# Start-up reordering: input loads in halves on one queue, gain scaling by half, and the first means moved inside the first matmul sweep

A Trainium2 kernel in raw Bass, reviewed for correctness before it was run.

## The reference

~~~python
import jax, jax.numpy as jnp
from jax import lax
import numpy as np
D_MODEL = 1024
BATCH = 1
SEQ = 1024
DEPTH = 2
DEC_BATCH = 8
DEC_SEQ = 4
PAST_LEN = 4096
PAGE_SIZE = 128
N_HEADS = 8
NOPE_DIM = 64
ROPE_DIM = 32
V_DIM = 64
Q_LORA = 256
KV_LORA = 128
MLA_WIDTH = N_HEADS * V_DIM
GM_GROUPS = 8
GM_HEAD_DIM = 64
GM_WIDTH = GM_GROUPS * GM_HEAD_DIM
CHUNK = 128
IN_WIDTH = Q_LORA + KV_LORA + ROPE_DIM + 2 * GM_WIDTH
D_FF = 4 * D_MODEL
ROPE_THETA = 10000.0
EPS = 1e-6
Q_BLOCK = 128
ATTN_SCALE = (NOPE_DIM + ROPE_DIM) ** -0.5
NEG_INF = -1e30
kernel_name = "hybrid_mla_chunk_gmlp_decode_step"
def rmsnorm(x, g):
    xf = x.astype(jnp.float32)
    y = xf * lax.rsqrt(jnp.mean(xf * xf, axis=-1, keepdims=True) + EPS)
    return (y * g.astype(jnp.float32)).astype(x.dtype)
def rope(x, pos):
    half = ROPE_DIM // 2
    freqs = ROPE_THETA ** (-jnp.arange(half, dtype=jnp.float32) / half)
    ang = pos.astype(jnp.float32)[:, None] * freqs[None, :]
    cos = jnp.cos(ang)[None, :, None, :]
    sin = jnp.sin(ang)[None, :, None, :]
    x1 = x[..., :half].astype(jnp.float32)
    x2 = x[..., half:].astype(jnp.float32)
    out = jnp.concatenate([x1 * cos - x2 * sin, x2 * cos + x1 * sin], axis=-1)
    return out.astype(x.dtype)
def project(h, pos, w_in, q_norm, w_uq, kv_norm, w_uk, v_norm):
    z = jnp.einsum('btd,de->bte', h, w_in)
    s1 = Q_LORA
    s2 = s1 + KV_LORA
    s3 = s2 + ROPE_DIM
    s4 = s3 + GM_WIDTH
    q_lat, c_kv, k_pe, u, v = jnp.split(z, [s1, s2, s3, s4], axis=-1)
    q = jnp.einsum('btr,rhe->bthe', rmsnorm(q_lat, q_norm), w_uq)
    q_nope, q_pe = q[..., :NOPE_DIM], q[..., NOPE_DIM:]
    q_pe = rope(q_pe, pos)
    q_abs = jnp.einsum('bthn,chn->bthc', q_nope, w_uk)
    c_kv = rmsnorm(c_kv, kv_norm)
    k_pe = rope(k_pe[:, :, None, :], pos)[:, :, 0, :]
    v = rmsnorm(v, v_norm)
    return q_abs, q_pe, c_kv, k_pe, u, v
def latent_attention(q_abs, q_pe, c_kv, k_pe, q_pos, k_pos, w_uv):
    s = (jnp.einsum('bqhc,bkc->bhqk', q_abs, c_kv, preferred_element_type=jnp.float32)
         + jnp.einsum('bqhr,bkr->bhqk', q_pe, k_pe, preferred_element_type=jnp.float32)) * ATTN_SCALE
    mask = k_pos[None, :] <= q_pos[:, None]
    s = jnp.where(mask[None, None], s, NEG_INF)
    p = jax.nn.softmax(s, axis=-1).astype(c_kv.dtype)
    o_lat = jnp.einsum('bhqk,bkc->bqhc', p, c_kv)
    o = jnp.einsum('bqhc,chv->bqhv', o_lat, w_uv)
    return o.reshape(o.shape[0], o.shape[1], MLA_WIDTH)
def prompt_attention(q_abs, q_pe, c_kv, k_pe, w_uv):
    B, T = q_abs.shape[0], q_abs.shape[1]
    nb = T // Q_BLOCK
    qa = q_abs.reshape(B, nb, Q_BLOCK, N_HEADS, KV_LORA).transpose(1, 0, 2, 3, 4)
    qp = q_pe.reshape(B, nb, Q_BLOCK, N_HEADS, ROPE_DIM).transpose(1, 0, 2, 3, 4)
    k_pos = jnp.arange(T, dtype=jnp.int32)
    def one_block(args):
        qa_b, qp_b, i = args
        q_pos = i * Q_BLOCK + jnp.arange(Q_BLOCK, dtype=jnp.int32)
        return latent_attention(qa_b, qp_b, c_kv, k_pe, q_pos, k_pos, w_uv)
    o = lax.map(one_block, (qa, qp, jnp.arange(nb, dtype=jnp.int32)))
    return o.transpose(1, 0, 2, 3).reshape(B, T, MLA_WIDTH)
def chunk_gating(u, v, w_s, b_s):
    B, T = u.shape[0], u.shape[1]
    n_chunks = -(-T // CHUNK)
    pad = n_chunks * CHUNK - T
    vp = jnp.pad(v, ((0, 0), (0, pad), (0, 0))).reshape(B, n_chunks, CHUNK, GM_GROUPS, GM_HEAD_DIM)
    w = w_s * jnp.tril(jnp.ones((CHUNK, CHUNK), dtype=w_s.dtype))
    mixed = jnp.einsum('gij,bnjgd->bnigd', w, vp) + b_s.T[None, None, :, :, None]
    mixed = mixed.reshape(B, n_chunks * CHUNK, GM_WIDTH)[:, :T]
    return u * mixed
def trunk_layer(x, pos, attend, nm_pre, nm_post, w_in, q_norm, w_uq, kv_norm, w_uk, w_uv,
                v_norm, w_s, b_s, w_out, nf_pre, nf_post, w_up, w_down):
    h = rmsnorm(x, nm_pre)
    q_abs, q_pe, c_kv, k_pe, u, v = project(h, pos, w_in, q_norm, w_uq, kv_norm, w_uk, v_norm)
    a_out = attend(q_abs, q_pe, c_kv, k_pe, w_uv)
    g_out = chunk_gating(u, v, w_s, b_s)
    mix = jnp.einsum('bte,ed->btd', jnp.concatenate([a_out, g_out], axis=-1), w_out)
    x = x + rmsnorm(mix, nm_post)
    hf = jnp.einsum('btd,df->btf', rmsnorm(x, nf_pre), w_up)
    f = jnp.einsum('btf,fd->btd', jnp.square(jax.nn.relu(hf)), w_down)
    x = x + rmsnorm(f, nf_post)
    return x, c_kv, k_pe, v
def setup_inputs(seed: int = 0) -> dict:
    key = jax.random.key(seed)
    ks = jax.random.split(key, 24)
    n_pages = PAST_LEN // PAGE_SIZE
    n_phys = (DEC_BATCH * n_pages * 5) // 4
    f32 = jnp.float32
    def nrm(k, shape, scale=1.0):
        return jax.random.normal(k, shape, f32) * scale
    def gain(k, shape):
        return 1.0 + 0.1 * jax.random.normal(k, shape, f32)
    page_table = jax.random.permutation(ks[4], n_phys)[:DEC_BATCH * n_pages]
    page_table = page_table.reshape(DEC_BATCH, n_pages).astype(jnp.int32)
    return {
        "x_prompt": nrm(ks[0], (BATCH, SEQ, D_MODEL)),
        "x_sample": nrm(ks[1], (DEC_BATCH, DEC_SEQ, D_MODEL)),
        "cache_kv_latent": nrm(ks[2], (DEPTH, n_phys, PAGE_SIZE, KV_LORA)),
        "cache_k_rope": nrm(ks[3], (DEPTH, n_phys, PAGE_SIZE, ROPE_DIM)),
        "page_table": page_table,
        "norm_mix_pre": gain(ks[5], (DEPTH, D_MODEL)),
        "norm_mix_post": gain(ks[6], (DEPTH, D_MODEL)),
        "w_in": nrm(ks[7], (DEPTH, D_MODEL, IN_WIDTH), D_MODEL ** -0.5),
        "q_norm": gain(ks[8], (DEPTH, Q_LORA)),
        "w_uq": nrm(ks[9], (DEPTH, Q_LORA, N_HEADS, NOPE_DIM + ROPE_DIM), Q_LORA ** -0.5),
        "kv_norm": gain(ks[10], (DEPTH, KV_LORA)),
        "w_uk": nrm(ks[11], (DEPTH, KV_LORA, N_HEADS, NOPE_DIM), KV_LORA ** -0.5),
        "w_uv": nrm(ks[12], (DEPTH, KV_LORA, N_HEADS, V_DIM), KV_LORA ** -0.5),
        "v_norm": gain(ks[13], (DEPTH, GM_WIDTH)),
        "w_spatial": nrm(ks[14], (DEPTH, GM_GROUPS, CHUNK, CHUNK), CHUNK ** -0.5),
        "b_spatial": gain(ks[15], (DEPTH, GM_GROUPS, CHUNK)),
        "w_out": nrm(ks[16], (DEPTH, MLA_WIDTH + GM_WIDTH, D_MODEL), (MLA_WIDTH + GM_WIDTH) ** -0.5),
        "norm_ffn_pre": gain(ks[17], (DEPTH, D_MODEL)),
        "norm_ffn_post": gain(ks[18], (DEPTH, D_MODEL)),
        "w_ff_up": nrm(ks[19], (DEPTH, D_MODEL, D_FF), D_MODEL ** -0.5),
        "w_ff_down": nrm(ks[20], (DEPTH, D_FF, D_MODEL), D_FF ** -0.5),
    }
def reference(x_prompt, x_sample, cache_kv_latent, cache_k_rope, page_table,
              norm_mix_pre, norm_mix_post, w_in, q_norm, w_uq, kv_norm, w_uk, w_uv,
              v_norm, w_spatial, b_spatial, w_out, norm_ffn_pre, norm_ffn_post,
              w_ff_up, w_ff_down):
    B, T = x_prompt.shape[0], x_prompt.shape[1]
    DB, DT = x_sample.shape[0], x_sample.shape[1]
    past_len = page_table.shape[1] * PAGE_SIZE
    pos_prompt = jnp.arange(T, dtype=jnp.int32)
    pos_sample = past_len + jnp.arange(DT, dtype=jnp.int32)
    xp, xs = x_prompt, x_sample
    ckv_p, kpe_p, ckv_s, kpe_s, v_s = [], [], [], [], []
    for l in range(DEPTH):
        weights = (norm_mix_pre[l], norm_mix_post[l], w_in[l], q_norm[l], w_uq[l], kv_norm[l],
                   w_uk[l], w_uv[l], v_norm[l], w_spatial[l], b_spatial[l], w_out[l],
                   norm_ffn_pre[l], norm_ffn_post[l], w_ff_up[l], w_ff_down[l])
        xp, c_p, k_p, _ = trunk_layer(xp, pos_prompt, prompt_attention, *weights)
        past_c = cache_kv_latent[l][page_table].reshape(DB, past_len, KV_LORA)
        past_k = cache_k_rope[l][page_table].reshape(DB, past_len, ROPE_DIM)
        k_pos = jnp.arange(past_len + DT, dtype=jnp.int32)
        def sample_attention(q_abs, q_pe, c_kv, k_pe, w_uv_l, past_c=past_c, past_k=past_k, k_pos=k_pos):
            keys_c = jnp.concatenate([past_c, c_kv], axis=1)
            keys_k = jnp.concatenate([past_k, k_pe], axis=1)
            return latent_attention(q_abs, q_pe, keys_c, keys_k, pos_sample, k_pos, w_uv_l)
        xs, c_s, k_s, vrows = trunk_layer(xs, pos_sample, sample_attention, *weights)
        ckv_p.append(c_p.reshape(B, T // PAGE_SIZE, PAGE_SIZE, KV_LORA))
        kpe_p.append(k_p.reshape(B, T // PAGE_SIZE, PAGE_SIZE, ROPE_DIM))
        ckv_s.append(c_s)
        kpe_s.append(k_s)
        v_s.append(vrows)
    new_kv_latent_prompt = jnp.stack(ckv_p, axis=0)
    new_k_rope_prompt = jnp.stack(kpe_p, axis=0)
    new_kv_latent_sample = jnp.stack(ckv_s, axis=0)
    new_k_rope_sample = jnp.stack(kpe_s, axis=0)
    new_chunk_v_sample = jnp.stack(v_s, axis=0)
    return (xp, xs, new_kv_latent_prompt, new_k_rope_prompt, new_kv_latent_sample, new_k_rope_sample, new_chunk_v_sample)
_drawn_inputs = setup_inputs
def setup_inputs(seed=0):
    import zlib
    import numpy as np
    out = dict(_drawn_inputs(seed))
    spreads = {}
    factors = {'cache_k_rope': 4.425, 'q_norm': 5.904}
    for name, (base, spread) in spreads.items():
        noise = np.random.default_rng([zlib.crc32(name.encode()), seed]).standard_normal(out[name].shape)
        drawn = base * np.exp(spread * noise) if base else spread * noise
        out[name] = __import__('jax').numpy.asarray(drawn.astype(out[name].dtype))
    for name, factor in factors.items():
        out[name] = (out[name] * factor).astype(out[name].dtype)
    return out
~~~

## The kernel before

This version passed the check below.

Parts that the change does not touch are left out, as marked.

~~~python
from contextlib import ExitStack
import numpy as np
import concourse.bass as bass
from concourse import mybir
F32 = mybir.dt.float32
F32R = mybir.dt.float32r
I32 = mybir.dt.int32
ALU = mybir.AluOpType
ACT = mybir.ActivationFunctionType
AX = mybir.AxisListType
P = 128
D = 1024
KD = D // P
DEPTH = 2
SEQ = 1024
DB, DT = 8, 4
NS = DB * DT
TOK = SEQ + NS
NG, GW = 3, TOK // 3
NB = SEQ // P
HEADS, NOPE, ROPE, VD = 8, 64, 32, 64
QL, CL = 256, 128
GM = 512
GROUPS = 8
FF = 4096
FB = 8
PAST, PAGE = 4096, 128
PAGES = PAST // PAGE
N_PHYS = DB * PAGES * 5 // 4
SCALE = float((NOPE + ROPE) ** -0.5)
NEG = -1e30
EPS = 1e-6
TW = 1024
NX = KD * NG
Z_Q, Z_C, Z_K, Z_V, Z_U, NZ = 0, 2, 3, 4, 8, 12
UNITS_IN, UNITS_Q, UNITS_OUT, UNITS_UP, UNITS_DOWN = NZ, 8, KD, 4, KD
TILES_Q = 2
T_OUT = NZ + TILES_Q
TILES_LAYER = T_OUT + KD + FB * 8
TILES_STREAM = TILES_LAYER - 4
UNITS_LAYER = UNITS_IN + UNITS_OUT + FB * (UNITS_UP + UNITS_DOWN)
G_MIX_PRE, G_MIX_POST, G_FFN_PRE, G_FFN_POST, G_Q, G_C, G_V, NGAIN = 0, 8, 16, 24, 32, 34, 35, 39
C_TRIG, C_ID, C_TRI, C_TRIL, C_NEW, C_WD = 0, TOK, TOK + P, TOK + 2 * P, TOK + 3 * P, TOK + 3 * P + 2 * NS
C_ROW = C_WD + NS
C_ALL = C_ROW + 1
QUADS, QB = DB // 4, 4
CHUNKS = PAST // 512
STEPS = QUADS * CHUNKS
CBUFS = 3
PAIRS = HEADS // 2
KQ = NOPE + ROPE
EARLY = 3
JOBS = [(u, j) for u in range(PAIRS) for j in ([0, 7, 1, 6, 2, 5, 3, 4] if u < PAIRS - 1 else [4, 3, 5, 2, 6, 1, 7, 0])]
HALVES = 2 * len(JOBS)
K_AT = {19: (2, 0), 23: (2, 1), 35: (3, 0), 39: (3, 1)}
X_ACT = 6
def ring_table():
    order = []
    for i in range(HALVES):
        ph, c = i % 4, i // 4
        big = JOBS[i // 2][1] >= 4
        order.append((("p", i, 0), "act"))
        if big:
            order.append((("p", i, 1), "dve"))
        if ph == 0:
            order += [(("d", c, 0), "act"), (("d", c, 1), "act")]
        if ph == 1:
            order += [(("d", c, 2), "dve"), (("d", c, 3), "act")]
            if c % CHUNKS == 0:
                order.append((("n", c // CHUNKS), "act"))
        if ph == 3:
            if i in K_AT:
                order.append((("k",) + K_AT[i], "act" if K_AT[i][1] == 0 else "dve"))
            order.append((("x", c), "act"))
# ... lines 75 to 81 left out
RING, RING_AT = ring_table()
RING_ACT = sum(row[1] == "act" for row in RING)
RING_DVE = len(RING) - RING_ACT
# ... lines 85 to 112 left out
def build(nc, xT, wst, gains, pre, wuq, wuk, wuv, wsp, bsp, cache_c, cache_k, pages, consts,
          yT, o_cp, o_kp, o_cs, o_ks, o_vs, x_spill):
    with ExitStack() as ctx:
        def sb(name, shape, dt=F32):
            return ctx.enter_context(nc.sbuf_tensor(name, shape, dt))
        def sem(name):
            return ctx.enter_context(nc.semaphore(name))
        with nc.sbuf_tensor("x2", [P, KD, TOK], F32) as x2:
            pass
        with nc.sbuf_tensor("free_a", [P, 4 * TOK], F32) as free_a:
            pass
        hh = sb("hh", [P, KD, TOK], F32R)
        with nc.sbuf_tensor("free_b", [P, 4 * TOK], F32) as free_b:
            pass
        hl = sb("hl", [P, KD, TOK], F32R)
        with nc.sbuf_tensor("x", [P, KD, TOK], F32) as x:
            pass
        with nc.sbuf_tensor("scratch", [P, KD * TOK], F32) as scr:
# ... lines 131 to 133 left out
        with nc.sbuf_tensor("z_low", [P, 10 * TOK], F32) as z_low:
            with nc.sbuf_tensor("zw", [P, 2, TOK], F32R) as zw:
# ... lines 136 to 186 left out
        olat = [cnf[:, 1152:1280], zf[:, 0:128]]
        cks = [f.rearrange("p (b r c) -> p b r c", b=QB, r=4)
               for f in (zf[:, 4224:6272], raw[:, :, :].rearrange("p s n -> p (s n)"), zf[:, 6784:8832])]
        tab = rinv[0:1, 512:768].bitcast(I32).rearrange("o (n q) -> o n q", q=4)
        row8 = stat[:, 58:62]
        rks = [zf[:, o:o + 512] for o in (6272, 8832, 9344)]
        probs = [zf[:, 9984:11008], zf[:, 11008:12032]]
        pd = zf[:, 12032:12544]
        pts = [tt.rearrange("p (k n) -> p k n", k=4) for tt in (t0[:, 0:512], t0[:, 512:1024], t1[:, 0:512], t1[:, 512:1024])]
        psum = ctx.enter_context(nc.psum_tensor("psum", [P, 8, 512], F32))
        ps = [psum[:, i, :] for i in range(8)]
        S = {}
        def count(name, per, credit=0):
            S[name] = Count(sem(name), per, credit)
            return S[name]
        raw_in = [count("raw_in0", 16 * (TILES_STREAM // 2 + 3)), count("raw_in1", 16 * (TILES_STREAM // 2 + 7))]
        split = count("split", TILES_STREAM, 2)
        wfree = count("wfree", TILES_STREAM, 2)
        nxt_in = count("nxt_in", 64, 32)
        nxt_new = count("nxt_new", 4, 2)
        w_hi = count("w_hi", 6)
        acc_full = count("acc_full", UNITS_LAYER, 2)
        acc_free = count("acc_free", UNITS_LAYER, 4)
        pg_full = count("pg_full", 6)
        pg_free = count("pg_free", 6)
        x_new = count("x_new", 2 * NX, NX)
        hh_new = count("hh_new", 2 * KD, KD)
        hl_new = count("hl_new", 2 * KD, KD)
        SQ_TILES = 2 + 1 + 4 + 6 + 8 + 4 + 8
        sq_full = count("sq_full", SQ_TILES, KD)
        sq_free = count("sq_free", SQ_TILES, KD + 2)
        fsq_full = count("fsq_full", 9)
        fsq_free = count("fsq_free", 9, 2)
        sum_full = count("sum_full", 11, 1)
        mean_full = count("mean_full", 21, NG)
        mean_read = count("mean_read", 21, NG)
        root_full = count("root_full", 11, 1)
        zn_done = count("zn_done", 3)
# ... lines 225 to 306 left out
        def acc(u):
            return psum[:, 3 * (u % 2):3 * (u % 2) + NG, 0:GW]
        def cols(g):
            return slice(g * GW, (g + 1) * GW)
        def tok(t):
            return slice(t * P, min((t + 1) * P, TOK))
        def ring_bank(key):
            return ps[4 + RING_AT[key] % 2]
        def by_group(r, g, n):
            return r[:, cols(g)].rearrange("p (o n) -> p o n", o=1).to_broadcast([P, n, GW])
        def two_banks(n):
            return psum[:, 2 * (n % 3):2 * (n % 3) + 2, 0:GW]
        turned_q = [(t0[:, :], t1[:, :]), (z[:, Z_Q, :], z[:, Z_Q + 1, :])]
        def val_bank(kb):
            return ps[(4, 5, 1, 3)[kb % 4]][:, :]
        def key_bank(u, h):
            return ps[(0, 2, 4, 5)[2 * u + h]]
        def raw_of(s):
            t = T_OUT + KD + 2 + s
            return 16 * (t // 2 - 1 + (3, 7)[s])
        def out_of_step(c):
            return c + 1 + c // CHUNKS + 1
        @block.sync
        def _(sp):
            sp.dma_start(gpre[:, :], pre[DEPTH - 1]).then_inc(pre_in.sem, 16)
            for u in range(2):
                sp.dma_start(nxt[u], wst[0, u]).then_inc(nxt_in.sem, 16)
            for k in range(X_ACT, KD):
                sp.dma_start(x[:, k, :], xT[k]).then_inc(s_x[k], 16)
            latents = cache_c.rearrange("(l g r) n -> l g r n", l=DEPTH, r=32)
            for l in range(DEPTH):
                at = Pos(l)
                def gather(c):
                    s = c % CBUFS
                    for b in range(QB):
                        _, names = nc.values_load_multi_w_load_instructions(
                            tab[0:1, (c // CHUNKS * QB + b) * CHUNKS + c % CHUNKS, :], [mybir.EngineType.SP], min_val=0, max_val=N_PHYS - 1,
                            skip_runtime_bounds_check_because="the table holds numbers of physical pages")
                        for r, page in enumerate(names):
                            own = slice(32 * r, 32 * r + 32)
                            sp.dma_start(cks[s][own, b].rearrange("p r c -> p (r c)"),
                                         latents[l, page]).then_inc(cache_in[s].sem, 16)
                def tile_in(t):
                    sp.wait_ge(split.sem, at.value(split, -1))
                    at.step(split)
                    sp.dma_start(raw[:, t % 2, :], wst[l, t if t < NZ else t - TILES_Q]).then_inc(raw_in[t % 2].sem, 16)
                for t in range(2, 4):
                    tile_in(t)
# ... lines 355 to 404 left out
                for q in range(4):
                    sp.dma_start(tab[0:1, :, q], pages[32 * q:32 * q + 1, :],
                                 allow_slow_non_contiguous=True).then_inc(tab_in.sem, 16)
                for a in range(2):
                    sp.wait_ge(qr_new.sem, at.value(qr_new, a + 1))
# ... lines 410 to 416 left out
                sp.dma_start(keys[NOPE:KQ, :, :],
                             z[0:ROPE, Z_K:Z_K + 1, 0:SEQ].to_broadcast([ROPE, 4, SEQ])).then_inc(kr_in.sem, 16)
                sp.wait_ge(tab_in.sem, at.value(tab_in, 16 * 4))
                sp.wait_ge(vt_full.sem, at.value(vt_full, NB + 1))
# ... lines 421 to 441 left out
                for u in range(2):
                    sp.dma_start(nxt[u], wst[l, T_OUT + KD - TILES_Q + u]).then_inc(nxt_in.sem, 16)
                for t in (T_OUT + 6, T_OUT + 7, T_OUT + KD + 2, T_OUT + KD + 3):
                    tile_in(t)
                for g in range(NG):
                    at.step(x_new, KD)
                    sp.wait_ge(x_new.sem, at.value(x_new))
                    sp.dma_start(x_spill.rearrange("k p t -> p k t")[:, :, cols(g)],
                                 x[:, :, cols(g)]).then_inc(x_stored.sem, 16)
                sp.dma_start(gpre[:, :], pre[l]).then_inc(pre_in.sem, 16)
                base = T_OUT + KD + 4
                with sp.Fori(0, FB - 1) as i:
                    at.enter(i, {split: 8})
                    for t in range(8):
                        sp.wait_ge(split.sem, at.value(split, -1))
                        at.step(split)
                        sp.dma_start(raw[:, t % 2, :],
                                     wst[l, i * 8 + (base - TILES_Q + t)]).then_inc(raw_in[t % 2].sem, 16)
                    at.leave(FB - 1)
                for t in range(base + (FB - 1) * 8, TILES_LAYER):
# ... lines 462 to 466 left out
                if l < DEPTH - 1:
                    sp.wait_ge(hid_l.sem, at.whole(hid_l, 4 * FB))
                    for u in range(2):
                        sp.dma_start(nxt[u], wst[l + 1, u]).then_inc(nxt_in.sem, 16)
                sp.dma_start(x2[:, :, :], x_spill.rearrange("k p t -> p k t")).then_inc(x_loaded.sem, 16)
                at.step(x_new, NX)
                at.done()
            for g in range(NG):
                for h in range(2):
                    sp.wait_ge(x_new.sem, Pos(DEPTH - 1).whole(x_new, NX + KD * g + KD // 2 * (h + 1)))
                    own = slice(KD // 2 * h, KD // 2 * (h + 1))
                    sp.dma_start(yT.rearrange("k p t -> p k t")[:, own, cols(g)], x[:, own, cols(g)]).then_inc(s_out, 16)
            sp.wait_ge(s_out, 16 * 2 * NG)
            sp.wait_ge(outs.sem, DEPTH * outs.per)
# ... lines 481 to 483 left out
        def _(pool):
            pool.memset(ones[:, :], 1.0).then_inc(s_init, 1)
            pool.memset(eps[:, :], EPS).then_inc(s_init, 1)
            pool.memset(stat[:, 30:31], 0.0).then_inc(split.sem, 2)
            pool.memset(stat[:, 31:32], 0.0).then_inc(wfree.sem, 2)
            pool.memset(stat[:, 62:63], 0.0).then_inc(fsq_free.sem, 2)
            for l in range(DEPTH):
# ... lines 491 to 507 left out
                def gate(t):
# ... lines 509 to 511 left out
                    uu = z[:, Z_U:Z_U + 4, t * P:t * P + w]
                    pool.tensor_tensor(uu, uu, gt[:, t % 2, :, 0:w], ALU.mult).then_inc(gated.sem, 1)
                def gather(c):
                    at_rows = bass.IndirectOffsetOnAxis(ap=krows[:, c:c + 1], axis=0)
# ... lines 516 to 536 left out
                        pool.wait_ge(rk_new.sem, at.value(rk_new, c - CBUFS + 1))
                    gather(c)
                at.step(raw_in[0], 16)
                pool.wait_ge(raw_in[0].sem, at.value(raw_in[0]))
                pool.wait_ge(t_full.sem, at.value(t_full, len(RING)))
                at.step(wfree)
                pool.tensor_tensor(zw[:, 0, 0:TW], raw[:, 0, :], ones[:, 0:1].to_broadcast([P, TW]), ALU.mult)
                pool.drain()
                pool.tensor_tensor(zw[:, 1, 0:TW], raw[:, 0, :], zw[:, 0, 0:TW].bitcast(F32),
                                   ALU.subtract).then_inc(split.sem, 1)
                at.step(split)
                split_tile(1)
                split_tiles(KD - 4)
                taken_elsewhere()
                split_tiles(TILES_LAYER - T_OUT - KD - 4)
                at.done()
        @block.scalar
        def _(act):
            for k in range(X_ACT):
                act.dma_start(x[:, k, :], xT[k]).then_inc(s_x[k], 16)
            act.preload_act_table_set("natural_log_exp_and_others")
            act.wait_ge(s_init, 2)
            def squares(tiles):
                for t in tiles:
                    n = at.layer * SQ_TILES + at.k.get(sq_full, 0)
                    act.wait_ge(sq_free.sem, at.value(sq_free, -1))
                    at.step(sq_free)
                    act.activation(tmp[n % 2][:, :], t, ACT.Square).then_inc(sq_full.sem, 1)
                    at.step(sq_full)
            def mean_bank(n):
                return ps[6 + n % 2][:, 0:GW]
            def logs(g, n, r):
                at.step(mean_full)
                act.wait_ge(mean_full.sem, at.value(mean_full))
                act.activation(r[:, cols(g)], mean_bank(at.value(mean_full) - 1), ACT.Ln, bias=eps[:, 0:1],
                               scale=1.0 / n).then_inc(mean_read.sem, 1)
                at.step(mean_read)
            def roots(n, r):
                for g in range(NG):
                    logs(g, n, r)
                act.drain()
                act.activation(r[:, :], r[:, :], ACT.Exp, scale=-0.5).then_inc(root_full.sem, 1)
                at.step(root_full)
            def root_of(g):
                logs(g, D, rinv)
                act.drain()
                act.activation(rinv[:, cols(g)], rinv[:, cols(g)], ACT.Exp, scale=-0.5).then_inc(root_full.sem, 1)
                at.step(root_full)
            def squares_x(ks):
                for k in ks:
                    act.wait_ge(x_new.sem, at.value(x_new, k + 1 - KD))
                    squares([x[:, k, :]])
            def high_h(ks, gain):
                for k in ks:
                    act.wait_ge(x_new.sem, at.value(x_new, k + 1 - KD))
                    act.activation(hh[:, k, :], x[:, k, :], ACT.Copy, scale=gain[:, k:k + 1]).then_inc(hh_new.sem, 1)
                    at.step(hh_new)
            def next_h(gain):
                at.step(x_new, NX)
                act.wait_ge(fsq_free.sem, at.value(fsq_free))
                squares_x((0, 1))
                high_h((0, 1, 2), gain)
                squares_x(range(2, KD))
                high_h(range(3, KD), gain)
                roots(D, rinv)
            def f_squares(two):
                at.step(fsq_free)
                act.wait_ge(fsq_free.sem, at.value(fsq_free, -2))
                act.activation(f_slot[at.k.get(fsq_full, 0) % 2], two, ACT.Square).then_inc(fsq_full.sem, 1)
                at.step(fsq_full)
            def high_w(s, raw_value, free_value):
                act.wait_ge(raw_in[s].sem, raw_value)
                act.wait_ge(wfree.sem, free_value)
                act.activation(wh[:, s, :], raw[:, s, :], ACT.Copy).then_inc(w_hi.sem, 1)
            act.wait_ge(pre_in.sem, Pos(0).value(pre_in))
            for k in range(KD):
                act.wait_ge(s_x[k], 16)
                act.wait_ge(sq_free.sem, k + 1)
                act.activation(tmp[k % 2][:, :], x[:, k, :], ACT.Square).then_inc(sq_full.sem, 1)
                act.activation(hh[:, k, :], x[:, k, :], ACT.Copy, scale=gpre[:, k:k + 1]).then_inc(hh_new.sem, 1)
            for g in range(NG):
                act.wait_ge(mean_full.sem, g + 1)
                act.activation(rinv[:, cols(g)], mean_bank(g), ACT.Ln, bias=eps[:, 0:1],
                               scale=1.0 / D).then_inc(mean_read.sem, 1)
            act.drain()
            act.activation(rinv[:, :], rinv[:, :], ACT.Exp, scale=-0.5).then_inc(root_full.sem, 1)
            act.wait_ge(s_first, 144)
            act.activation(idr[:, :], ident, ACT.Copy)
            act.activation(trir[:, :], tri, ACT.Copy).then_inc(s_rnd, 1)
            for l in range(DEPTH):
                at = Pos(l)
                at.step(small_in, 16)
                act.wait_ge(small_in.sem, at.value(small_in))
                act.wait_ge(fsq_free.sem, at.value(fsq_free))
                at.step(x_stored, 16)
                for first, n in ((Z_Q, 2), (Z_C, 1), (Z_V, 4)):
                    act.wait_ge(acc_free.sem, at.value(acc_free, first + n - 2))
                    squares([z[:, first + k, :] for k in range(n)])
                    if first == Z_Q:
                        act.wait_ge(x_stored.sem, at.value(x_stored))
                        act.wait_ge(hl_new.sem, at.value(hl_new))
                    if first == Z_C:
                        act.wait_ge(qz_new.sem, at.value(qz_new, 1))
                        act.activation(qh, z[:, Z_Q:Z_Q + 2, :], ACT.Copy).then_inc(qh_new.sem, 1)
                    roots(n * P, rin2)
                def take_v(t):
                    m = P if t < NB else NS
                    act.wait_ge(vt_full.sem, at.value(vt_full, t + 1))
                    if t >= 2:
                        act.wait_ge(mix_full.sem, at.value(mix_full, t - 1))
                    act.activation(vn[0:m, t % 2, :], ps[6][0:m, :], ACT.Copy).then_inc(vt_free.sem, 1)
                def take_q(t):
                    act.wait_ge(q_full.sem, at.value(q_full, t + 1))
                    act.activation(groups(qs[0][0:NOPE, t, :]), acc(t)[0:NOPE], ACT.Copy).then_inc(q_act.sem, 1)
                def gate_high(t):
                    act.wait_ge(gated.sem, at.value(gated, t + 1))
                    act.activation(hh[:, 4:8, tok(t)], z[:, Z_U:Z_U + 4, tok(t)], ACT.Copy).then_inc(gate_h.sem, 1)
                def take_vals(kb):
                    act.wait_ge(v_full.sem, at.value(v_full, kb + 1))
                    act.activation(vals[:, kb, :], val_bank(kb), ACT.Copy).then_inc(v_act.sem, 1)
                def take_cn(n):
                    act.wait_ge(ct_full.sem, at.value(ct_full, n + 1))
                    src = ps[6 if n == 1 else 7][:, 0:480].rearrange("p (t n) -> p t n", t=3)
                    if n < 2:
                        act.activation(cn[:, 3 * n:3 * n + 3, :], src, ACT.Copy).then_inc(ct_free.sem, 1)
                    else:
                        act.activation(cn[:, 6:8, :], src[:, 0:2], ACT.Copy)
                        act.activation(cn[0:NS, 8, :], src[0:NS, 2], ACT.Copy).then_inc(ct_free.sem, 1)
                act.wait_ge(wkc_full.sem, at.value(wkc_full, 1))
                act.activation(wkc, ps[7][:, :], ACT.Copy).then_inc(wkc_new.sem, 1)
                take_v(0)
                for t in range(NB + 1):
# ... lines 669 to 678 left out
                def take_key(u, h):
                    act.wait_ge(k_full.sem, at.value(k_full, 2 * u + h + 1))
                    act.activation(keys[0:NOPE, 2 * u, 512 * h:512 * h + 512], key_bank(u, h)[0:NOPE, :],
                                   ACT.Copy).then_inc(k_act.sem, 1)
                def turned(key):
                    n = RING_AT[key]
# ... lines 685 to 691 left out
                def take_o(k):
                    u, j = JOBS[k]
                    act.wait_ge(o_full.sem, at.value(o_full, k + 1))
                    act.activation(hh[:, u, tok(j)], ps[6][:, 0:P], ACT.Copy).then_inc(o_hi.sem, 1)
                def take_pt(i):
                    n = min(4, JOBS[i // 2][1] + 1)
                    turned(("p", i, 0))
                    act.activation(pts[2 * (i % 2)][:, 0:n, :],
                                   ring_bank(("p", i, 0))[:, 0:n * P].rearrange("p (k n) -> p k n", k=n),
                                   ACT.Copy).then_inc(t_act.sem, 1)
                def take_keys(c, b):
                    turned(("d", c, b))
                    act.activation(ctt[b], ring_bank(("d", c, b)), ACT.Copy).then_inc(t_act.sem, 1)
                def new_exp(quad):
                    act.wait_ge(dmax.sem, at.value(dmax, quad * (CHUNKS + 1) + 1))
                    act.activation(pd[:, 0:NS], ps[7][:, 0:NS], ACT.Exp, bias=stat[:, 10:11],
                                   accum_out=stat[:, 14:15]).then_inc(dexp.sem, 1)
                def new_pt(quad):
                    turned(("n", quad))
                    act.activation(ptd[0:NS, 0, :], ring_bank(("n", quad))[0:NS, 0:P], ACT.Copy).then_inc(t_act.sem, 1)
                def step_exp(c):
                    s = (c % CHUNKS + 1) % 2
# ... lines 714 to 718 left out
                def step_pt(c):
                    turned(("x", c))
                    act.activation(ptd, ring_bank(("x", c)).rearrange("p (r n) -> p r n", r=4),
                                   ACT.Copy).then_inc(t_act.sem, 1)
                def more_keys(u):
                    turned(("k", u, 0))
                    bank = ring_bank(("k", u, 0))
                    act.activation(keys[0:NOPE, 2 * (u % 2), 0:512], bank[0:NOPE, :], ACT.Copy)
                    act.activation(keys[0:NOPE, 2 * (u % 2) + 1, 0:512], bank[NOPE:P, :], ACT.Copy).then_inc(t_act.sem, 1)
                gate_high(NB)
                act.wait_ge(qa_full.sem, at.value(qa_full, 1))
                act.activation(qd.rearrange("p (x h t) -> p h x t", x=DB, h=HEADS),
                               ps[6][:, 0:256].rearrange("p (h x t) -> p h x t", h=HEADS, x=DB),
                               ACT.Copy).then_inc(qa_new.sem, 1)
                act.wait_ge(vs_out.sem, at.value(vs_out, 16))
                take_key(0, 0)
# ... lines 735 to 746 left out
                for i in range(HALVES):
# ... lines 748 to 763 left out
                    if ph == 3:
# ... lines 765 to 768 left out
                        if c == CHUNKS:
                            turned(("f", 0))
                            act.activation(olat[0], ring_bank(("f", 0))[:, 0:P], ACT.Copy).then_inc(t_act.sem, 1)
                take_o(len(JOBS) - 1)
                act.wait_ge(of_full.sem, at.value(of_full, 1))
                act.activation(olat[1], ps[7][:, 0:P], ACT.Copy).then_inc(ol_new.sem, 1)
                act.wait_ge(uv_full.sem, at.value(uv_full, 1))
                act.activation(hh[:, 0:4, SEQ:TOK], ps[6][:, 0:P].rearrange("p (u n) -> p u n", u=4),
                               ACT.Copy).then_inc(uv_hi.sem, 1)
                at.step(acc_full, UNITS_IN - 2)
                for m in range(UNITS_OUT - 2):
# ... lines 780 to 785 left out
                    at.step(sq_full)
                    act.activation(groups(z[:, m, :]), acc(m), ACT.Copy).then_inc(acc_free.sem, 1)
                def take_last(g):
                    if g < NG - 1:
# ... lines 790 to 812 left out
                def hidden():
                    for j in range(4):
# ... lines 815 to 818 left out
                        act.drain()
                        act.activation(hidh[:, j, :], z[:, 10 + s, :], ACT.Copy).then_inc(hid_h.sem, 1)
                        at.step(hid_h)
                with act.Fori(0, FB - 1) as i:
# ... lines 823 to 847 left out
                if l < DEPTH - 1:
                    to = Pos(l + 1)
                    high_w(0, to.whole(raw_in[0], 16), to.whole(wfree, -1))
                    high_w(1, to.whole(raw_in[1], 16), to.whole(wfree, 0))
                    at.step(pre_in, 16)
                    act.wait_ge(pre_in.sem, at.value(pre_in))
                    next_h(gpre)
                at.done()
        @block.vector
        def _(dve):
            dve.memset(stat[:, 26:27], 0.0).then_inc(acc_free.sem, 2)
            dve.memset(stat[:, 27:28], 0.0).then_inc(sq_free.sem, 2)
            def scale_next(gain):
                for u in range(2):
                    by = gain.rearrange("p (k o) -> p k o", o=1).to_broadcast([P, KD, P])
                    w = nxt[u].rearrange("p (k n) -> p k n", k=KD)
                    dve.tensor_tensor(w, w, by, ALU.mult).then_inc(nxt_new.sem, 1)
            dve.wait_ge(pre_in.sem, Pos(0).value(pre_in))
            dve.wait_ge(nxt_in.sem, 32)
            scale_next(gpre[:, :])
            for k in range(KD):
                dve.wait_ge(s_x[k], 16)
                dve.memset(stat[:, 50 + k:51 + k], 0.0).then_inc(x_new.sem, NG)
                dve.wait_ge(sq_full.sem, k + 1)
                if k == 0:
                    ins = dve.tensor_copy(sacc[:, :], t0[:, :])
                else:
                    dve.drain()
                    ins = dve.tensor_tensor(sacc[:, :], sacc[:, :], tmp[k % 2][:, :], ALU.add)
                ins.then_inc(sq_free.sem, 1)
                if k == KD - 1:
                    dve.drain()
                    dve.memset(stat[:, 24:25], 0.0).then_inc(sum_full.sem, 1)
                dve.wait_ge(hh_new.sem, k + 1)
                dve.scalar_tensor_tensor(out=hl[:, k, :], in0=x[:, k, :], scalar=gpre[:, k:k + 1],
                                         in1=hh[:, k, :].bitcast(F32), op0=ALU.mult,
                                         op1=ALU.subtract).then_inc(hl_new.sem, 1)
            dve.wait_ge(s_first, 144)
            for l in range(DEPTH):
                at = Pos(l)
                def accumulate(k):
                    sl = (at.layer * SQ_TILES + at.k.get(sq_full, 0)) % 2
                    at.step(sq_full)
                    if k:
                        dve.drain()
                    dve.wait_ge(sq_full.sem, at.value(sq_full))
                    if k == 0:
                        dve.wait_ge(root_full.sem, at.value(root_full))
                        ins = dve.tensor_copy(sacc[:, :], tmp[sl][:, :])
                    else:
                        ins = dve.tensor_tensor(sacc[:, :], sacc[:, :], tmp[sl][:, :], ALU.add)
                    ins.then_inc(sq_free.sem, 1)
# ... lines 900 to 905 left out
                def finish_sums():
                    dve.drain()
                    dve.memset(stat[:, 24:25], 0.0).then_inc(sum_full.sem, 1)
                    at.step(sum_full)
                def root():
                    at.step(root_full)
                    dve.wait_ge(root_full.sem, at.value(root_full))
                def after_f(g, pairs):
# ... lines 914 to 921 left out
                    finish_sums()
                def low_h(ks, gain):
                    for k in ks:
                        at.step(hh_new)
                        dve.wait_ge(hh_new.sem, at.value(hh_new))
                        dve.scalar_tensor_tensor(out=hl[:, k, :], in0=x[:, k, :], scalar=gain[:, k:k + 1],
                                                 in1=hh[:, k, :].bitcast(F32), op0=ALU.mult,
                                                 op1=ALU.subtract).then_inc(hl_new.sem, 1)
                        at.step(hl_new)
                def new_x(g, p, xin, gain):
# ... lines 932 to 936 left out
                    for k in (2 * p, 2 * p + 1):
                        dve.scalar_tensor_tensor(out=x[:, k, cols(g)], in0=z[:, k, cols(g)],
                                                 scalar=gn[:, gain + k:gain + k + 1], in1=xin[:, k, cols(g)],
                                                 op0=ALU.mult, op1=ALU.add).then_inc(x_new.sem, 1)
                        at.step(x_new)
                def low_w(s, hi_value):
# ... lines 943 to 950 left out
                dve.wait_ge(root_full.sem, at.value(root_full))
                def take_z(*units):
                    for u in units:
                        if u >= 2:
                            at.step(acc_full)
                        dve.wait_ge(acc_full.sem, at.whole(acc_full, u - 1))
                        dve.tensor_tensor(groups(z[:, u, :]), acc(u), groups(rinv[:, :]),
                                          ALU.mult).then_inc(acc_free.sem, 1)
                def norm_z(first, n, gain, done):
                    root()
# ... lines 961 to 1231 left out
                def block_of(first, last):
# ... lines 1233 to 1238 left out
                    for j in range(4):
                        at.step(acc_full)
                        dve.wait_ge(acc_full.sem, at.value(acc_full))
                        dve.scalar_tensor_tensor(out=groups(z[:, 8 + j % 2, :]), in0=acc(j), scalar=0.0,
                                                 in1=groups(rinv[:, :]), op0=ALU.max,
                                                 op1=ALU.mult).then_inc(acc_free.sem, 1)
                        dve.drain()
                        dve.memset(stat[:, 25:26], 0.0).then_inc(act_new.sem, 1)
# ... lines 1247 to 1285 left out
                if l < DEPTH - 1:
                    at.step(pre_in, 16)
                    dve.wait_ge(pre_in.sem, at.value(pre_in))
                    at.step(nxt_in, 32)
                    dve.wait_ge(nxt_in.sem, at.value(nxt_in))
                    scale_next(gpre[:, :])
                take_down(0, 0)
# ... lines 1293 to 1302 left out
                new_x(0, 2, *post)
                new_x(0, 3, *post)
                take_down(1, 2)
                new_x(1, 0, *post)
                after_f(2, 2)
                for p in range(1, 4):
                    new_x(1, p, *post)
                for p in range(4):
                    new_x(2, p, *post)
                if l < DEPTH - 1:
                    sums(KD)
                    low_w(0, at.whole(w_hi, 5))
                    low_h(range(EARLY), gpre)
                at.done()
        @block.tensor
        def _(pe):
            pe.wait_ge(s_init, 2)
            pe.wait_ge(nxt_new.sem, 2)
            for k in range(KD):
                pe.wait_ge(s_x[k], 16)
                for u in range(2):
                    for g in range(NG):
                        ins = pe.matmul(bank3(u, g), nxt[u][:, k * P:k * P + P], x[:, k, cols(g)],
                                        start=(k == 0), stop=(k == KD - 1))
                    if k == KD - 1:
                        ins.then_inc(acc_full.sem, 1)
            pe.wait_ge(sum_full.sem, 1)
            for g in range(NG):
                if g == 2:
                    pe.wait_ge(mean_read.sem, 1)
                pe.matmul(ps[6 + g % 2][:, 0:GW], ones[:, :], sacc[:, cols(g)],
                          start=True, stop=True).then_inc(mean_full.sem, 1)
            pe.wait_ge(s_first, 144)
            for l in range(DEPTH):
                at = Pos(l)
                def take_tile():
                    at.step(split)
                    pe.wait_ge(split.sem, at.value(split))
                held = [0]
                def release(ins):
                    if held[0]:
                        ins.then_inc(wfree.sem, held[0])
                        at.step(wfree, held[0])
                        held[0] = 0
                def release_now():
                    pe.wait_ge(acc_full.sem, at.value(acc_full))
                    pe.sem_inc(wfree.sem, 1)
                    at.step(wfree)
                    held[0] = 0
                def passes(hi, lo, mh, ml, u, k, gs, first, last):
# ... lines 1353 to 1373 left out
                def mean(g):
                    pe.wait_ge(mean_read.sem, at.value(mean_full, -1))
                    pe.matmul(ps[6 + at.value(mean_full) % 2][:, 0:GW], ones[:, :], sacc[:, cols(g)],
                              start=True, stop=True).then_inc(mean_full.sem, 1)
                    at.step(mean_full)
                def means():
                    at.step(sum_full)
                    pe.wait_ge(sum_full.sem, at.value(sum_full))
                    for g in range(NG):
                        mean(g)
                def mean_of(g):
                    at.step(sum_full)
                    pe.wait_ge(sum_full.sem, at.value(sum_full))
                    mean(g)
                def three(bank, u_w, k, mh, ml, g, first, last):
# ... lines 1389 to 1394 left out
                def next_pair(free):
                    at.step(nxt_new, 2)
                    pe.wait_ge(nxt_new.sem, at.value(nxt_new))
                    for g in range(NG):
                        free(g)
# ... lines 1400 to 1841 left out
def _constants():
    pos = np.concatenate([np.arange(SEQ), np.tile(PAST + np.arange(DT), DB)]).astype(np.float32)
# ... lines 1844 to 1863 left out
def kernel(**inputs):
# ... lines 1865 to 1874 left out
    def tiles(m, n):
        L, K, N = m.shape
# ... lines 1877 to 1903 left out
    ins = [nc.dram_tensor(k, v.shape, mybir.dt.from_np(v.dtype), kind="ExternalInput").ap() for k, v in arrays.items()]
    shapes = {"yT": (KD, P, TOK), "o_cp": (DEPTH, NB, P, CL), "o_kp": (DEPTH, NB, P, ROPE), "o_cs": (DEPTH, NS, CL),
              "o_ks": (DEPTH, NS, ROPE), "o_vs": (DEPTH, NS, GM)}
    outs = [nc.dram_tensor(k, s, F32, kind="ExternalOutput").ap() for k, s in shapes.items()]
    spill = nc.dram_tensor("x_spill", (KD, P, TOK), F32, kind="Internal").ap()
# ... lines 1909 to 1916 left out
~~~

## The change

The change shortens the time before layer 0 can run. The first two weight tiles arrive in column halves, interleaved with the pieces of `x` on the sync queue, so that scaling and the first matmuls can start once the first half is in. ScalarE does all the squares first and VectorE finishes their sum before it computes `hl`. TensorE runs the three mean matmuls at `k == 5`, so the reciprocal root is computed while the remaining products run, and unit 0 finishes before unit 1.

~~~diff
--- before.py
+++ after.py
@@ -52,9 +52,8 @@
 EARLY = 3
 JOBS = [(u, j) for u in range(PAIRS) for j in ([0, 7, 1, 6, 2, 5, 3, 4] if u < PAIRS - 1 else [4, 3, 5, 2, 6, 1, 7, 0])]
 HALVES = 2 * len(JOBS)
 K_AT = {19: (2, 0), 23: (2, 1), 35: (3, 0), 39: (3, 1)}
-X_ACT = 6
 def ring_table():
     order = []
     for i in range(HALVES):
         ph, c = i % 4, i // 4
@@ -201,10 +200,10 @@
             return S[name]
         raw_in = [count("raw_in0", 16 * (TILES_STREAM // 2 + 3)), count("raw_in1", 16 * (TILES_STREAM // 2 + 7))]
         split = count("split", TILES_STREAM, 2)
         wfree = count("wfree", TILES_STREAM, 2)
-        nxt_in = count("nxt_in", 64, 32)
-        nxt_new = count("nxt_new", 4, 2)
+        nxt_in = count("nxt_in", 64, 64)
+        nxt_new = count("nxt_new", 4, 4)
         w_hi = count("w_hi", 6)
         acc_full = count("acc_full", UNITS_LAYER, 2)
         acc_free = count("acc_free", UNITS_LAYER, 4)
         pg_full = count("pg_full", 6)
@@ -327,13 +326,14 @@
         def out_of_step(c):
             return c + 1 + c // CHUNKS + 1
         @block.sync
         def _(sp):
-            sp.dma_start(gpre[:, :], pre[DEPTH - 1]).then_inc(pre_in.sem, 16)
-            for u in range(2):
-                sp.dma_start(nxt[u], wst[0, u]).then_inc(nxt_in.sem, 16)
-            for k in range(X_ACT, KD):
-                sp.dma_start(x[:, k, :], xT[k]).then_inc(s_x[k], 16)
+            for half in range(2):
+                part = slice(TW // 2 * half, TW // 2 * half + TW // 2)
+                for u in range(2):
+                    sp.dma_start(nxt[u][:, part], wst[0, u][:, part]).then_inc(nxt_in.sem, 16)
+                for k in range(2 * half, 2 + (KD - 2) * half):
+                    sp.dma_start(x[:, k, :], xT[k]).then_inc(s_x[k], 16)
             latents = cache_c.rearrange("(l g r) n -> l g r n", l=DEPTH, r=32)
             for l in range(DEPTH):
                 at = Pos(l)
                 def gather(c):
@@ -551,10 +551,9 @@
                 split_tiles(TILES_LAYER - T_OUT - KD - 4)
                 at.done()
         @block.scalar
         def _(act):
-            for k in range(X_ACT):
-                act.dma_start(x[:, k, :], xT[k]).then_inc(s_x[k], 16)
+            act.dma_start(gpre[:, :], pre[DEPTH - 1]).then_inc(pre_in.sem, 16)
             act.preload_act_table_set("natural_log_exp_and_others")
             act.wait_ge(s_init, 2)
             def squares(tiles):
                 for t in tiles:
@@ -607,20 +606,24 @@
             def high_w(s, raw_value, free_value):
                 act.wait_ge(raw_in[s].sem, raw_value)
                 act.wait_ge(wfree.sem, free_value)
                 act.activation(wh[:, s, :], raw[:, s, :], ACT.Copy).then_inc(w_hi.sem, 1)
-            act.wait_ge(pre_in.sem, Pos(0).value(pre_in))
             for k in range(KD):
                 act.wait_ge(s_x[k], 16)
                 act.wait_ge(sq_free.sem, k + 1)
                 act.activation(tmp[k % 2][:, :], x[:, k, :], ACT.Square).then_inc(sq_full.sem, 1)
-                act.activation(hh[:, k, :], x[:, k, :], ACT.Copy, scale=gpre[:, k:k + 1]).then_inc(hh_new.sem, 1)
+            act.wait_ge(pre_in.sem, Pos(0).value(pre_in))
+            def first_high(ks):
+                for k in ks:
+                    act.activation(hh[:, k, :], x[:, k, :], ACT.Copy, scale=gpre[:, k:k + 1]).then_inc(hh_new.sem, 1)
+            first_high(range(4))
             for g in range(NG):
                 act.wait_ge(mean_full.sem, g + 1)
                 act.activation(rinv[:, cols(g)], mean_bank(g), ACT.Ln, bias=eps[:, 0:1],
                                scale=1.0 / D).then_inc(mean_read.sem, 1)
             act.drain()
             act.activation(rinv[:, :], rinv[:, :], ACT.Exp, scale=-0.5).then_inc(root_full.sem, 1)
+            first_high(range(4, KD))
             act.wait_ge(s_first, 144)
             act.activation(idr[:, :], ident, ACT.Copy)
             act.activation(trir[:, :], tri, ACT.Copy).then_inc(s_rnd, 1)
             for l in range(DEPTH):
@@ -862,10 +865,14 @@
                     by = gain.rearrange("p (k o) -> p k o", o=1).to_broadcast([P, KD, P])
                     w = nxt[u].rearrange("p (k n) -> p k n", k=KD)
                     dve.tensor_tensor(w, w, by, ALU.mult).then_inc(nxt_new.sem, 1)
             dve.wait_ge(pre_in.sem, Pos(0).value(pre_in))
-            dve.wait_ge(nxt_in.sem, 32)
-            scale_next(gpre[:, :])
+            for half in range(2):
+                dve.wait_ge(nxt_in.sem, 32 * (half + 1))
+                for u in range(2):
+                    by = gpre[:, 4 * half:4 * half + 4].rearrange("p (k o) -> p k o", o=1).to_broadcast([P, KD // 2, P])
+                    w = nxt[u][:, TW // 2 * half:TW // 2 * half + TW // 2].rearrange("p (k n) -> p k n", k=KD // 2)
+                    dve.tensor_tensor(w, w, by, ALU.mult).then_inc(nxt_new.sem, 1)
             for k in range(KD):
                 dve.wait_ge(s_x[k], 16)
                 dve.memset(stat[:, 50 + k:51 + k], 0.0).then_inc(x_new.sem, NG)
                 dve.wait_ge(sq_full.sem, k + 1)
@@ -877,8 +884,9 @@
                 ins.then_inc(sq_free.sem, 1)
                 if k == KD - 1:
                     dve.drain()
                     dve.memset(stat[:, 24:25], 0.0).then_inc(sum_full.sem, 1)
+            for k in range(KD):
                 dve.wait_ge(hh_new.sem, k + 1)
                 dve.scalar_tensor_tensor(out=hl[:, k, :], in0=x[:, k, :], scalar=gpre[:, k:k + 1],
                                          in1=hh[:, k, :].bitcast(F32), op0=ALU.mult,
                                          op1=ALU.subtract).then_inc(hl_new.sem, 1)
@@ -1317,22 +1325,25 @@
         @block.tensor
         def _(pe):
             pe.wait_ge(s_init, 2)
             pe.wait_ge(nxt_new.sem, 2)
-            for k in range(KD):
+            for k, units in [(k, (0, 1)) for k in range(KD - 2)] + [(k, (u,)) for u in range(2) for k in (KD - 2, KD - 1)]:
                 pe.wait_ge(s_x[k], 16)
-                for u in range(2):
+                if k == KD // 2:
+                    pe.wait_ge(nxt_new.sem, 4)
+                if k == 5:
+                    pe.wait_ge(sum_full.sem, 1)
+                    for g in range(NG):
+                        if g == 2:
+                            pe.wait_ge(mean_read.sem, 1)
+                        pe.matmul(ps[6 + g % 2][:, 0:GW], ones[:, :], sacc[:, cols(g)],
+                                  start=True, stop=True).then_inc(mean_full.sem, 1)
+                for u in units:
                     for g in range(NG):
                         ins = pe.matmul(bank3(u, g), nxt[u][:, k * P:k * P + P], x[:, k, cols(g)],
                                         start=(k == 0), stop=(k == KD - 1))
                     if k == KD - 1:
                         ins.then_inc(acc_full.sem, 1)
-            pe.wait_ge(sum_full.sem, 1)
-            for g in range(NG):
-                if g == 2:
-                    pe.wait_ge(mean_read.sem, 1)
-                pe.matmul(ps[6 + g % 2][:, 0:GW], ones[:, :], sacc[:, cols(g)],
-                          start=True, stop=True).then_inc(mean_full.sem, 1)
             pe.wait_ge(s_first, 144)
             for l in range(DEPTH):
                 at = Pos(l)
                 def take_tile():
~~~

## The check

The check is the build for the chip, then a run in the instruction-level simulator with its race detector on. The run must end, and the outputs must be finite and agree with the reference within bounds. The ways it can end:

A. it passes
B. a data race: two accesses to the same memory (SBUF, PSUM or DRAM) that nothing orders, a PSUM bank conflict among them
C. a semaphore race: a wait that different increments can meet, or an increment or clear that is not ordered with a wait and can change what the wait sees
D. deadlock or hang: instructions wait on each other for ever, whether the build finds the cycle, the simulator stops, or the run times out
E. NaN or inf turns up in an output or on the way
F. wrong values: finite, but they differ from the reference by more than the check allows
G. a read of memory that was never written or still holds another tile's data, or an access out of bounds
H. the build refuses the kernel: no space, an operand or instruction that the hardware rules do not allow, or a check of the builder such as low-precision accumulation
I. the chip stops the program with an error

## The review, before the run

**Least trusted: `nxt_in` during start-up.** The sync engine issues four transfers that each do `.then_inc(nxt_in.sem, 16)`. They are the two first halves, then `x[0]` and `x[1]`, then the two second halves. No wait on the sync engine separates them, so all four can be in flight together and the semaphore can reach 64.

VectorE then does `dve.wait_ge(nxt_in.sem, 32 * (half + 1))`. The second wait, for 64, needs every increment and is sound. The first, for 32, is meant to say that both first halves have landed, but it counts increments without knowing whose they are.

The Trainium skill's page "DMA: Bandwidth & Descriptors" says that a transfer's 16 increments come from engines that finish independently. It also says completion is not FIFO per issuing queue, and that two transfers in flight on one semaphore can satisfy a wait early. Suppose one of 16 engines lags and has posted nothing. Eleven others that have each posted for three transfers give 33, and the wait passes with a first half incomplete. VectorE would then scale `nxt[u][:, 0:512]` in place while the load is still writing it.

The previous version waited once for 32 with exactly 32 outstanding. The rest of the kernel keeps to that rule: one `s_x[k]` per piece of `x`, `raw_in0` and `raw_in1` per slot, `cache_in[s]` per slot, and `tab_in` waited at its full 64. The partial wait is new. The large `x` transfers in between make an early pass unlikely in time, but they order nothing.

**Semaphore totals.**
- `nxt_in`: start-up gives 64, matching the credit. Layer 0 adds 32 + 32, so layer 1's in-layer wait is 64 + 64 + 32 = 160, which equals what was issued.
- `nxt_new`: four start-up increments match the credit of 4. They come from VectorE in order, so TensorE's waits for 2 and 4 are exact.
- `pre_in`: the first load moves to the ACT queue. The next load of `gpre` follows the layer's `x_new` waits, long after the first use.
- `hh_new`: 4 + 4 = 8. `hl_new`: 8. `acc_full`: one increment at `k == 7` for each unit, 2 in all.
- `sq_free`: 2 initially, then one per addition. ScalarE's wait for `k + 1` protects both `tmp` buffers as before.

**Deadlock.** At `k == 5` TensorE waits for `sum_full`. That needs VectorE's eight additions, which need ScalarE's squares, which need `s_x` and `sq_free`. ScalarE issues `first_high(range(4))` before it waits for `mean_full`, and that call needs only `gpre`. VectorE's `hl` loop waits for `hh_new` after `sum_full` is signalled. There is no cycle.

**PSUM.** `acc(u)` occupies banks 0 to 5, and `bank3` presumably names the same banks. The means use `ps[6]` and `ps[7]`, so their `start=True` clears nothing in the open groups. The third mean reuses `ps[6]` after `mean_read` reaches 1.

**Coverage.** The pieces of `x` are 0–1 and 2–7. TensorE's list covers `k` 0–5 for both units, then 6, 7 for unit 0 and 6, 7 for unit 1. Each group starts at 0 and stops at 7, and `k == 4` and `k == 5` each occur once.

**Reuse.** `take_z(0)` may now run while unit 1 still reads `x[:, 6:8, :]` and `nxt[1]`. It writes `z[:, 0, :]`, which is separate from `x`. The address of `nxt` is not shown, but unit 1 could already be unfinished at that moment before the change. `sacc` is rewritten only after `root_full`.

**Shapes and numerics.** A half is `[P, 512]`, viewed as `[P, 4, P]` against four broadcast gains. Sums per output keep the same order of `k`.

Chances: A 0.20, B 0.08, C 0.65, D 0.02, E 0.01, F 0.02, G 0.01, H 0.01, I 0.00.
Forecast: C.

## The result

The version failed with a semaphore race.

~~~text
SemaphoreRace: DVE (I-6993) waits for semaphore $104 nxt_in >= 32, which can be met by SP (I-52) (incremented it to 16), SP (I-53) (incremented it to 32) and also by SP (I-56) (incremented it to 48), SP (I-57) (incremented it to 64): on hardware the wait may pass after either.
~~~

## The repair

A later version passed the same check. Against the failing version:

~~~diff
--- before.py
+++ after.py
@@ -195,19 +195,19 @@
         psum = ctx.enter_context(nc.psum_tensor("psum", [P, 8, 512], F32))
         ps = [psum[:, i, :] for i in range(8)]
         S = {}
         def count(name, per, credit=0):
             S[name] = Count(sem(name), per, credit)
             return S[name]
         raw_in = [count("raw_in0", 16 * (TILES_STREAM // 2 + 3)), count("raw_in1", 16 * (TILES_STREAM // 2 + 7))]
         split = count("split", TILES_STREAM, 2)
         wfree = count("wfree", TILES_STREAM, 2)
-        nxt_in = count("nxt_in", 64, 64)
+        nxt_in = count("nxt_in", 64, 32)
         nxt_new = count("nxt_new", 4, 4)
         w_hi = count("w_hi", 6)
         acc_full = count("acc_full", UNITS_LAYER, 2)
         acc_free = count("acc_free", UNITS_LAYER, 4)
         pg_full = count("pg_full", 6)
         pg_free = count("pg_free", 6)
         x_new = count("x_new", 2 * NX, NX)
         hh_new = count("hh_new", 2 * KD, KD)
         hl_new = count("hl_new", 2 * KD, KD)
@@ -218,18 +218,19 @@
         fsq_free = count("fsq_free", 9, 2)
         sum_full = count("sum_full", 11, 1)
         mean_full = count("mean_full", 21, NG)
         mean_read = count("mean_read", 21, NG)
         root_full = count("root_full", 11, 1)
         zn_done = count("zn_done", 3)
         x_stored = count("x_stored", 64)
         x_loaded = count("x_loaded", 32)
         s_first = sem("first_loads")
+        s_half = sem("first_half")
         s_x = [sem(f"x_first{k}") for k in range(KD)]
         pre_in = count("pre_in", 16, 16)
         small_in = count("small_in", 16)
         gate_in = count("gate_in", 16 * (2 + DB))
         wd_zero = count("wd_zero", 1)
         ws_ready = count("ws_ready", 1)
         outs = count("outs", 16 * 4)
         wkt_in = count("wkt_in", 16)
         wkc_full = count("wkc_full", 1)
@@ -324,19 +325,19 @@
             t = T_OUT + KD + 2 + s
             return 16 * (t // 2 - 1 + (3, 7)[s])
         def out_of_step(c):
             return c + 1 + c // CHUNKS + 1
         @block.sync
         def _(sp):
             for half in range(2):
                 part = slice(TW // 2 * half, TW // 2 * half + TW // 2)
                 for u in range(2):
-                    sp.dma_start(nxt[u][:, part], wst[0, u][:, part]).then_inc(nxt_in.sem, 16)
+                    sp.dma_start(nxt[u][:, part], wst[0, u][:, part]).then_inc(nxt_in.sem if half else s_half, 16)
                 for k in range(2 * half, 2 + (KD - 2) * half):
                     sp.dma_start(x[:, k, :], xT[k]).then_inc(s_x[k], 16)
             latents = cache_c.rearrange("(l g r) n -> l g r n", l=DEPTH, r=32)
             for l in range(DEPTH):
                 at = Pos(l)
                 def gather(c):
                     s = c % CBUFS
                     for b in range(QB):
                         _, names = nc.values_load_multi_w_load_instructions(
@@ -861,19 +862,19 @@
             dve.memset(stat[:, 26:27], 0.0).then_inc(acc_free.sem, 2)
             dve.memset(stat[:, 27:28], 0.0).then_inc(sq_free.sem, 2)
             def scale_next(gain):
                 for u in range(2):
                     by = gain.rearrange("p (k o) -> p k o", o=1).to_broadcast([P, KD, P])
                     w = nxt[u].rearrange("p (k n) -> p k n", k=KD)
                     dve.tensor_tensor(w, w, by, ALU.mult).then_inc(nxt_new.sem, 1)
             dve.wait_ge(pre_in.sem, Pos(0).value(pre_in))
             for half in range(2):
-                dve.wait_ge(nxt_in.sem, 32 * (half + 1))
+                dve.wait_ge(nxt_in.sem if half else s_half, 32)
                 for u in range(2):
                     by = gpre[:, 4 * half:4 * half + 4].rearrange("p (k o) -> p k o", o=1).to_broadcast([P, KD // 2, P])
                     w = nxt[u][:, TW // 2 * half:TW // 2 * half + TW // 2].rearrange("p (k n) -> p k n", k=KD // 2)
                     dve.tensor_tensor(w, w, by, ALU.mult).then_inc(nxt_new.sem, 1)
             for k in range(KD):
                 dve.wait_ge(s_x[k], 16)
                 dve.memset(stat[:, 50 + k:51 + k], 0.0).then_inc(x_new.sem, NG)
                 dve.wait_ge(sq_full.sem, k + 1)
                 if k == 0:
~~~

## Which parts matter

Each of these was run through the same check:

- only the part of the repair at lines 204 to 204 (from `nxt_in = count("nxt_in", 64, 64)`) of the failing version: failed with a semaphore race, as before
- only the part of the repair at lines 227 to 227 (from `s_x = [sem(f"x_first{k}") for k in range(KD)]`) of the failing version: failed with a semaphore race, as before
- the repair without its part at lines 204 to 204 (from `nxt_in = count("nxt_in", 64, 64)`) of the failing version: deadlocked ("DeadlockException: Deadlock detected! / simulate(): machine quiescent with 44 timeline(s) still parked — deadlock: /   core 0 I-13675: parked on DeviceAcquire { device: Engine { engine: PE, component: WAIT_STAGE }, role: OTHER, parts: DeviceParts { mask: 65535, mode: 0 } }")
- the repair without its part at lines 333 to 333 (from `sp.dma_start(nxt[u][:, part], wst[0, u][:, part]).then_inc(nxt_in.sem,`) of the failing version: deadlocked ("DeadlockException: Deadlock detected! / simulate(): machine quiescent with 10 timeline(s) still parked — deadlock: /   core 0 I-21898: parked on SemWait { wait: SyncWait { sync_type: semaphore, id: 100, ant_name: Some("raw_in0"), wait_mode: sem_ge_reg, wait_value: None, wait_reg: Some("Pool_tmp_4819") }, receive_overhead_ns: 8 }")
- the repair without its part at lines 870 to 870 (from `dve.wait_ge(nxt_in.sem, 32 * (half + 1))`) of the failing version: deadlocked ("DeadlockException: Deadlock detected! / simulate(): machine quiescent with 32 timeline(s) still parked — deadlock: /   core 0 I-21898: parked on SemWait { wait: SyncWait { sync_type: semaphore, id: 100, ant_name: Some("raw_in0"), wait_mode: sem_ge_reg, wait_value: None, wait_reg: Some("Pool_tmp_4819") }, receive_overhead_ns: 8 }")

## Why

The fault is in the start-up of the first two weight tiles. SyncE runs `for half in range(2)` and, in each trip, issues two loads with `.then_inc(nxt_in.sem, 16)`. Two loads of `x` follow the first pair, and no wait on SyncE separates the trips. All four weight loads can therefore be in flight at once, and `nxt_in` ends at 64.

VectorE waits twice on the same semaphore: `dve.wait_ge(nxt_in.sem, 32 * (half + 1))`, so for 32 and then for 64. The wait for 64 needs all four loads. The wait for 32 is meant for the first two, but any increments adding up to 32 meet it.

The tool's numbers fit the loop. I-52 and I-53 are the loads of the first trip for `u` 0 and 1, counted to 16 and 32. Two `x` loads (`k` 0 and 1) take the next two places. I-56 and I-57 are the loads of the second trip, counted to 48 and 64. The message says that the wait for 32 can be met by the first pair "and also by" the second.

The repair gives each half its own semaphore. The first pair raises `s_half`, the second raises `nxt_in`, and VectorE waits for 32 on `s_half` and then on `nxt_in`. Each wait now has exactly 32 outstanding, so it passes only when both of its loads are complete. This is a cure: the ambiguous count is gone.

The credit `count("nxt_in", 64, 32)` goes with it, because start-up now adds 32 to `nxt_in`, not 64.

The runs of parts bear this out:
- The credit alone, or the declaration of `s_half` alone, leaves the same race.
- Without the SyncE line, nothing raises `s_half`. VectorE's wait for `s_half` stands in the first trip of its start-up loop, no code raises that semaphore, and the kernel deadlocks.
- Without the VectorE line, start-up raises `nxt_in` to 32 only. VectorE stands at its second start-up wait, for 64. The next code that raises `nxt_in` is SyncE's load `wst[l, T_OUT + KD - TILES_Q + u]` in layer 0, behind waits such as those on `qr_new` and `vt_full`. VectorE waits for SyncE, which needs layer 0's progress, and that does not come while VectorE is in start-up.
- Without the credit line, start-up passes, but every later wait asks for 32 more than is ever issued by then. With a credit of 64, a wait after the first 32 of layer 0 asks for 96 when 64 have been issued. The next 32 are loaded only after SyncE's wait on `hid_l`. The run deadlocks.

So the SyncE line, the VectorE line and the credit are each needed. The repair without the declaration of `s_half` was not run, but the other two lines name it.

The rest of the change stays as it was in the passing version: `gpre` loaded from the ScalarE queue, the squares before `first_high`, the separate `hl` loop, the means at `k == 5` and the new order of the matmuls. None of it caused this failure.

The deadlock messages name a parked TensorE instruction or a `raw_in0` wait, not the waits argued above. The mid-layer wait on `nxt_in` is among the lines left out. That part of the explanation rests on counts, not on tool text.

## On a chip

Yes, it could: VectorE could scale a first half in place before that load had fully landed, and late bytes could then stay unscaled or be mixed with scaled ones. This rests on the Trainium skill's page "DMA: Bandwidth & Descriptors", which says that completion is not in order and that stale data was measured on trn2 when two transfers in flight shared a semaphore. No run on a chip is shown, so how often it would happen here is not settled.

## The review in hindsight

The review named the fault and the letter. The deciding step was to ask which increments could meet each wait, and not only whether the totals agree: "it counts increments without knowing whose they are". It noted that no wait on SyncE separates the four loads, that the wait for 64 is sound and that the wait for 32 is not. It then worked an example of its own on the skill page's rule, eleven engines at three increments each giving 33.

It also contrasted the single wait in the version before, for 32 with exactly 32 outstanding. Its check that the credit of `nxt_in` must equal what start-up issues is borne out by the run without the credit line, which deadlocked.

One remark under Reuse was wrong, without effect on the forecast: before the change, unit 1 was already finished when `take_z(0)` ran, because VectorE waits for `root_full` first and TensorE issued the means behind it after both units. The other suspicions it closed stayed closed in the repaired version, which keeps the rest of the change and passes.

## What to carry to other kernels

When one load is split into parts so that work can start early, check every wait below the full total: if a later part can be in flight on the same semaphore while an earlier one still is, the wait does not say which part has landed. Matching totals do not show this. Give each part its own semaphore, wait for its full count, and correct any starting credit that the rest of the kernel adds to its counts, since a stale credit deadlocked here.
